# A change to a kernel

A Trainium2 kernel in Tile. Each change is traced through the code before it is run; then its result is given, and at the end why.

## The inputs

From the reference program:

~~~python
D_MODEL = 1024
BATCH = 1
SEQ = 512
DEPTH = 2
HEAD_DIM = 64
SWA_Q_HEADS = 8
SWA_KV_HEADS = 2
SWA_G = SWA_Q_HEADS // SWA_KV_HEADS
DSA_Q_HEADS = 8
DSA_KV_HEADS = 1
DSA_G = DSA_Q_HEADS // DSA_KV_HEADS
IDX_HEADS = 8
IDX_DIM = 32
TOPK_MAX = 256
WINDOW = 128
BLOCK = 128
ROPE_THETA = 10000.0
PLE_DIM = 256
MIX_WIDTH = (SWA_Q_HEADS + DSA_Q_HEADS) * HEAD_DIM
D_FF = -(-(8 * D_MODEL) // (3 * 256)) * 256
DN_ALPHA = (2 * DEPTH) ** 0.25
DN_BETA = (8 * DEPTH) ** -0.25
LN_EPS = 1e-5
NEG = -1e30
IN_SIZES = (SWA_Q_HEADS * HEAD_DIM, SWA_KV_HEADS * HEAD_DIM, SWA_KV_HEADS * HEAD_DIM,
            DSA_Q_HEADS * HEAD_DIM, DSA_KV_HEADS * HEAD_DIM, DSA_KV_HEADS * HEAD_DIM,
            IDX_HEADS * IDX_DIM, IDX_DIM, IDX_HEADS)
IN_COLS = sum(IN_SIZES)
kernel_name = "hymba_swa_sink_dsa_deepnorm_ple"
_drawn_inputs = setup_inputs
def setup_inputs(seed: int = 0) -> dict:
    key = jax.random.key(seed)
    ks = jax.random.split(key, 20)
    nrm = lambda k, shape, scale: jax.random.normal(k, shape, jnp.float32) * scale
    L = DEPTH
    offs = jax.random.randint(ks[2], (BATCH, 1), 0, 1024)
    positions = (offs + jnp.arange(SEQ)[None, :]).astype(jnp.int32)
    return {
        "x": nrm(ks[0], (BATCH, SEQ, D_MODEL), 1.0),
        "p": nrm(ks[1], (DEPTH, BATCH, SEQ, PLE_DIM), 1.0),
        "positions": positions,
        "ln_in_g": 1.0 + nrm(ks[3], (D_MODEL,), 0.02),
        "ln_in_b": nrm(ks[4], (D_MODEL,), 0.02),
        "w_in": nrm(ks[5], (L, D_MODEL, IN_COLS), D_MODEL ** -0.5),
        "attn_sinks": nrm(ks[6], (L, SWA_Q_HEADS), 0.5),
        "idx_k_g": 1.0 + nrm(ks[7], (L, IDX_DIM), 0.02),
        "idx_k_b": nrm(ks[8], (L, IDX_DIM), 0.02),
        "w_o": nrm(ks[9], (L, MIX_WIDTH, D_MODEL), DN_BETA * MIX_WIDTH ** -0.5),
        "ln1_g": 1.0 + nrm(ks[10], (L, D_MODEL), 0.02),
        "ln1_b": nrm(ks[11], (L, D_MODEL), 0.02),
        "w_gu": nrm(ks[12], (L, D_MODEL, 2 * D_FF), D_MODEL ** -0.5),
        "w_down": nrm(ks[13], (L, D_FF, D_MODEL), DN_BETA * D_FF ** -0.5),
        "w_pg": nrm(ks[14], (L, D_MODEL, D_MODEL), D_MODEL ** -0.5),
        "w_pp": nrm(ks[15], (L, PLE_DIM, D_MODEL), DN_BETA * PLE_DIM ** -0.5),
        "ln2_g": 1.0 + nrm(ks[16], (L, D_MODEL), 0.02),
        "ln2_b": nrm(ks[17], (L, D_MODEL), 0.02),
    }
def setup_inputs(seed=0):
    import zlib
    import numpy as np
    out = dict(_drawn_inputs(seed))
    spreads = {}
    factors = {'ln_in_g': 2.79, 'attn_sinks': 22.689, 'idx_k_g': 8.0, 'idx_k_b': 8.0, 'ln_in_b': 2.898}
    for name, (base, spread) in spreads.items():
        noise = np.random.default_rng([zlib.crc32(name.encode()), seed]).standard_normal(out[name].shape)
        drawn = base * np.exp(spread * noise) if base else spread * noise
        out[name] = __import__('jax').numpy.asarray(drawn.astype(out[name].dtype))
    for name, factor in factors.items():
        out[name] = (out[name] * factor).astype(out[name].dtype)
    return out
~~~

## The kernel

This version passes the check below. Lines that stand in the diff are not repeated here, as marked.

~~~python
import math
from contextlib import ExitStack
import numpy as np
import concourse.bass as bass
import concourse.tile as tile
from concourse import mybir
from concourse._compat import with_exitstack
F32 = mybir.dt.float32
F32R = mybir.dt.float32r
I32 = mybir.dt.int32
AF = mybir.ActivationFunctionType
OP = mybir.AluOpType
L = 2
S = 512
D = 1024
NT = S // 128
KT = D // 128
HD = 64
NH = 8
IH = 8
ID = 32
TOPK = 128
FF = 2816
PD = 256
EPS = 1e-5
ALPHA = (2 * L) ** 0.25
NEG = -1e30
TAKEN = -3e38
# ... lines 29 to 36 stand in the diff
        self.now = 0.0
        self.held = []
    def later(self, delay, fn):
        self.held.append((self.now + delay, fn))
    def tick(self, cost):
        self.now += cost
        while self.held and self.held[0][0] <= self.now:
            self.held.pop(0)[1]()
    def flush(self):
        while self.held:
            self.held.pop(0)[1]()
    def run(self, *streams):
        live = [[0.0, n, g, r] for n, (g, r) in enumerate(streams)]
        while live:
            live.sort(key=lambda e: e[:2])
            for e in live:
                try:
                    c = next(e[2])
                except StopIteration:
                    live.remove(e)
                    break
                if c is not None:
                    c, pace = c if isinstance(c, tuple) else (c, c)
                    e[0] += pace / e[3]
                    self.tick(c)
                    break
            else:
                assert self.held, "every stream waits"
                self.held.pop(0)[1]()
@with_exitstack
def hybrid_kernel(ctx: ExitStack, tc: tile.TileContext, x, p, positions, ln_in_g, ln_in_b, w_in,
                  attn_sinks, idx_k_g, idx_k_b, w_o, ln1_g, ln1_b, w_gu, w_down, w_pg, w_pp,
                  ln2_g, ln2_b, inv_freq, out):
    nc = tc.nc
    PE, V, A, G, SP = nc.tensor, nc.vector, nc.scalar, nc.gpsimd, nc.sync
    const = ctx.enter_context(tc.tile_pool(name="const", bufs=1))
    wst = ctx.enter_context(tc.tile_pool(name="wst", bufs=3))
# ... lines 74 to 84 stand in the diff
        return slots.tile([128, 512], dt, name="slot", tag="slot")
    def t2k(dt=F32):
        return tmp.tile([128, 512], dt, name="t2k", tag="t2k")
    def sm(n, name):
        return small.tile([128, n], F32, name=name, tag=name)
    def bcast_row(dst, src_ap, off, n):
# ... lines 91 to 99 stand in the diff
        b_t = const.tile([128, D], F32, name="lnb", tag="lnb")
        bcast_row(g_t, g_ap, off, D)
# ... lines 102 to 107 stand in the diff
    def rows(w, k, a, c0, c1):
        return w[k * 128:(k + a) * 128, c0:c1]
    GROUPS = ((0, 6), (6, FF // 256))
    for l in range(L):
        for k in range(0, KT, 2):
            plan(2, rows(w_in[l], k, 2, QI, NIN))
        for k in range(0, KT, 2):
            plan(2, rows(w_in[l], k, 2, KA, KA + 256), rows(w_in[l], k, 2, KB, KB + 128))
        for c in (QA, QA + 256, QB, QB + 256):
            for k in range(0, KT, 4):
                plan(4, rows(w_in[l], k, 4, c, c + 256))
        for k0 in (0, 4):
            for h in range(2):
                for k in range(k0, k0 + 4, 2):
                    plan(2, rows(w_o[l], k, 2, h * 512, (h + 1) * 512))
        for lo, hi in GROUPS:
            for f in range(lo, hi):
                for c in (f * 256, FF + f * 256):
                    for k in range(0, KT, 4):
                        plan(4, rows(w_gu[l], k, 4, c, c + 256))
            for h in range(2):
                for f in range(lo, hi):
                    plan(2, rows(w_down[l], 2 * f, 2, h * 512, (h + 1) * 512))
        for h in range(2):
            for k in range(0, KT, 2):
                plan(2, rows(w_pg[l], k, 2, h * 512, (h + 1) * 512), extra=h == 1)
            plan(2, rows(w_pp[l], 0, 2, h * 512, (h + 1) * 512), extra=h == 1)
    wst_live, w_live = {}, {}
    W_AHEAD, ST_AHEAD = 5, 3
    wpos = dict(dma=0, split=0, use=0, room=W_AHEAD)
    def w_pump():
        while True:
            go = False
            if wpos["dma"] < len(wq) and wpos["dma"] < wpos["split"] + ST_AHEAD:
                a, cols, _ = wq[wpos["dma"]]
                n = sum(ap.shape[1] for ap in cols)
                st = wst.tile([128, 1024], F32, name="wst", tag="wst")
                sv = st[:, :a * n].rearrange("p (a n) -> p a n", a=a)
                o = 0
                for ap in cols:
                    SP.dma_start(sv[:, :, o:o + ap.shape[1]], ap.rearrange("(a p) n -> p a n", p=128))
                    o += ap.shape[1]
                wst_live[wpos["dma"]] = st
                wpos["dma"] += 1
                go = True
            if wpos["split"] < wpos["dma"] and (wpos["room"] or wq[wpos["split"]][2]):
                i = wpos["split"]
                a, cols, extra = wq[i]
                n = sum(ap.shape[1] for ap in cols)
                st = wst_live.pop(i)
                if extra:
                    w = [[slot() for _ in range(a)] for _ in range(2)]
                    for k in range(a):
                        A.copy(w[0][k], st[:, k * n:(k + 1) * n])
                        V.tensor_tensor(w[1][k], st[:, k * n:(k + 1) * n], w[0][k], OP.subtract)
                    w_live[i] = w
                else:
                    wpos["room"] -= 1
                    w = wsp.tile([128, 2, 1024], F32R, name="wsp", tag="wsp")
                    A.copy(w[:, 0, :a * n], st[:, :a * n])
                    G.tensor_tensor(w[:, 1, :a * n], st[:, :a * n], w[:, 0, :a * n], OP.subtract)
                    w = w[:, :, :a * n].rearrange("p s (a n) -> p s a n", a=a)
                    w_live[i] = [[w[:, r, k] for k in range(a)] for r in range(2)]
                wpos["split"] += 1
                go = True
            if not go:
                return
    def w_take():
        i = wpos["use"]
        wpos["use"] += 1
        assert i in w_live, (i, wpos)
        return w_live.pop(i)
    def w_rel():
# ... lines 181 to 186 stand in the diff
        PE.matmul(o, sl, mh, start=False, stop=stop)
    jp = const.tile([128, 128], I32, name="jp")
    G.iota(jp, pattern=[[1, 128]], base=0, channel_multiplier=-1)
    idf = const.tile([128, 128], F32, name="idf")
    V.tensor_scalar(idf, jp, 0.0, None, op0=OP.is_equal)
    idr = const.tile([128, 128], F32R, name="idr")
    V.tensor_copy(idr, idf)
    causal = const.tile([128, S], F32, name="causal")
    G.memset(causal[:, :S - 128], 0.0)
    V.tensor_scalar(causal[:, S - 128:], jp, 0.0, NEG, op0=OP.is_gt, op1=OP.mult)
    win = const.tile([128, 256], F32, name="win")
    V.tensor_scalar(win[:, :128], jp, 0.0, NEG, op0=OP.is_le, op1=OP.mult)
# ... lines 199 to 226 stand in the diff
        rs = rstd_of(mv[:, 1:2])
        nm = sm(1, "lnm")
        V.scalar_tensor_tensor(nm, mv[:, 0:1], -1.0, rs, op0=OP.mult, op1=OP.mult)
        c = slice(512, D)
        A.activation(xt[t][:, c], xt[t][:, c], AF.Identity, bias=nm, scale=rs)
# ... lines 232 to 240 stand in the diff
        ts = slice(t * 128, (t + 1) * 128)
        for j in range(KT // 4):
            ps = bank("tp", 2)
            for i in range(4):
                k = 4 * j + i
                PE.transpose(ps[:, i * 128:(i + 1) * 128], xt[t][:, k * 128:(k + 1) * 128], idf)
# ... lines 247 to 260 stand in the diff
    sin64 = const.tile([128, NT, 64], F32, name="sin64")
    cos32 = const.tile([128, NT, 32], F32, name="cos32")
    sin32 = const.tile([128, NT, 32], F32, name="sin32")
    def split_bits(v, bits):
        e = math.floor(math.log2(abs(v)))
        q = 2.0 ** (e - bits + 1)
        return math.floor(v / q) * q
    def rotary():
# ... lines 269 to 309 stand in the diff
    def turn(dst, src, n):
        ps = bank("tp", 2, F32R)
        for i in range(n):
            PE.transpose(ps[:, i * 128:(i + 1) * 128], src[:, i * 128:(i + 1) * 128], idr)
        A.copy(dst, ps[:, :n * 128])
    ALL = ((0, 1), (2, 3))
    TAIL = ((0, 1), (2,), (3,))
    def tok(t):
        return slice(t * 128, (t + 1) * 128)
    def from_f(t, k):
        return fh[:, k, tok(t)], fl[:, k, tok(t)]
    def take(n):
        return [w_take() for _ in range(n)]
    def project(ws, n, blocks, lhs, done, last, nk=KT):
        a = nk // len(ws)
        ps = [acc() for _ in blocks]
        for k in range(nk):
            wh, wl = (ws[k // a][r][k % a] for r in range(2))
            for i, t in enumerate(blocks):
                xh, xl = lhs(t, k)
                mm3(ps[i][:, :n], xh, xl, wh, wl, k == 0, k == nk - 1)
            if last and k % a == a - 1:
                w_rel()
            yield 3 * len(blocks) * 0.218 * n / 512
        for i, t in enumerate(blocks):
            done(t, ps[i])
    for l in range(L):
        kT = {(c, s): slot() for c in range(3) for s in range(2)}
# ... lines 338 to 354 stand in the diff
                V.tensor_scalar(wi[t], ps[:, 288:296], IH ** -0.5 * ID ** -0.5, None, op0=OP.mult)
                qs = [slot(), slot()]
                r1 = ps[:, :256].rearrange("p (n d) -> p n d", n=IH)
# ... lines 358 to 365 stand in the diff
                ready.add(("i", t))
                order.tick(0.6)
            order.later(D_GI, turns)
        def kv_out(t, ps):
            vt[t] = slot(F32)
            G.memset(vt[t][:, :448], 0.0)
            kss = []
            for c0, n, o in ((0, 2, 0), (2, 1, 256)):
                ks = slot()
                kv = ks[:, :n * 256].rearrange("p (n s u d) -> p n s u d", n=n, s=2, u=2)
                rope(ps[:, o:o + n * 64].rearrange("p (n d) -> p n d", n=n), t, n, HD, kv[:, :, 0], kv[:, :, 1], 2)
                for i in range(n):
                    v = o + (n + i) * 64
                    A.copy(vt[t][:, 64 + 128 * (c0 + i):128 * (c0 + i + 1)], ps[:, v:v + 64])
                kss.append((c0, n, ks))
            def turns():
                for c0, n, ks in kss:
                    pt = bank("tp", 2, F32R)
                    for i in range(2 * n):
                        PE.transpose(pt[:, i * 128:(i + 1) * 128], ks[:, i * 128:(i + 1) * 128], idr)
                    for i in range(2 * n):
                        A.copy(kT[c0 + i // 2, i % 2][:, tok(t)], pt[:, i * 128:(i + 1) * 128])
                ready.add(("k", t))
                order.tick(0.4)
            order.later(D_K, turns)
        def q_out(kind, g):
            def f(t, ps):
                qs = slot()
                qv = qs.rearrange("p (n s d) -> p n s d", n=4, s=2)
                rope(ps[:, :256].rearrange("p (n d) -> p n d", n=4), t, 4, HD, qv[:, :, 0], qv[:, :, 1], 1)
                def turns():
                    qo = slot()
                    turn(qo, qs, 4)
                    qT[kind, t, g] = qo
                    ready.add((kind, t, g))
                    order.tick(0.3)
                order.later(D_Q, turns)
            return f
        def wait(*keys):
            while not all(k in ready for k in keys):
# ... lines 406 to 412 stand in the diff
                    ps = bank("sc", 2)
                    PE.matmul(ps[:, :nk], qiT[t, h // 4][:, (h % 4) * 128:(h % 4 + 1) * 128], kiT[:, :nk],
                              start=True, stop=True)
                    r = t2k()
                    A.activation(r[:, :nk], ps[:, :nk], AF.Relu)
                    V.scalar_tensor_tensor(work[t], r[:, :nk], wi[t][:, h:h + 1],
                                           causal[:, S - nk:] if h == 0 else work[t], op0=OP.mult, op1=OP.add)
                    yield 0.22 * nk / 512, IDX_PACE
                ready.add(("w", t))
        def topk():
            for t in range(1, NT):
                yield from wait(("w", t))
                w = work[t]
                for _ in range(TOPK // 8):
                    m8 = sm(8, "m8")
                    V.max(m8, w)
                    V.match_replace(w, m8, w, TAKEN)
                    yield 1e-3
                V.tensor_scalar(w, w, TAKEN / 2, NEG, op0=OP.is_gt, op1=OP.mult)
                ready.add(("s", t))
        def scores(kind, t, g, st):
            if kind == "a":
                k0, nk, c = max(0, t - 1) * 128, (256 if t else 128), g
                mask = win if t else win[:, 128:]
                yield from wait((kind, t, g), *[("k", b) for b in range(max(2, t + 1))])
            else:
                k0, nk, c = 0, (t + 1) * 128, 2
                yield from wait((kind, t, g), *[("k", b) for b in range(max(2, t + 1))], *[("s", t)] * (t > 0))
# ... lines 441 to 447 stand in the diff
                    ps, e = bank("sc", 2), t2k()
                o = j % per * nn
                for s in range(2):
# ... lines 451 to 465 stand in the diff
                A.activation(ek, ek, AF.Exp)
# ... lines 467 to 473 stand in the diff
            c = g if kind == "a" else 2
            o = acc()[:, :256].rearrange("p (a n) -> p a n", a=2)
            pts = {}
            if kind == "b":
                yield from wait("x read")
            def pv(b):
                for u in range(2):
                    f = 64 + 128 * c - 64 * u
                    PE.matmul(o, vt[b0 + b][:, f:f + 128], pts[b][:, u], start=b == 0 and u == 0,
                              stop=b == nb - 1 and u == 1)
            for b in range(nb):
                ps = bank("tp", 2)
                for j in range(4):
                    PE.transpose(ps[:, j * 128:(j + 1) * 128], es[j][:, b * 128:(b + 1) * 128], idf)
                pt = t2k()
                A.copy(pt, ps)
                pts[b] = pt.rearrange("p (a u n) -> p u a n", a=2, u=2)
                yield 0.44
                if b:
                    pv(b - 1)
                    yield 0.87
            pr = bank("tp", 2)
            for a in range(2):
                PE.transpose(pr[:, a * 128:(a + 1) * 128], rb[:, a * 128:(a + 1) * 128], idf)
            tt = t2k()
            rr, of = (tt[:, i * 256:(i + 1) * 256].rearrange("p (a n) -> p a n", a=2) for i in range(2))
            A.copy(rr, pr[:, :256].rearrange("p (a n) -> p a n", a=2))
            yield 0.44
            pv(nb - 1)
            yield 0.87
            V.tensor_tensor(of, o, rr, OP.mult)
            if kind == "a":
                m = ma[t, g] = slot().rearrange("p (s a n) -> p s a n", s=2, a=2)
                hi, lo = m[:, 0], m[:, 1]
            else:
                k = 4 + 2 * g
                hi, lo = fh[:, k:k + 2, tok(t)], fl[:, k:k + 2, tok(t)]
            A.copy(hi, of)
            G.tensor_tensor(lo, of, hi, OP.subtract)
            ready.add(("m" + kind, t, g))
        units = [("a", t, g) for g in range(2) for t in range(NT)] + [("b", t, g) for t in range(NT) for g in range(2)]
        def attention():
            st = {}
            for i in range(len(units) + AHEAD):
                gs = []
                if i < len(units):
                    st[i] = []
                    gs.append(scores(*units[i], st[i]))
                if i >= AHEAD:
                    gs.append(values(*units[i - AHEAD], st.pop(i - AHEAD)))
                while gs:
                    none = True
                    for g in list(gs):
                        try:
                            c = next(g)
                        except StopIteration:
                            gs.remove(g)
                            none = False
                            continue
                        if c is not None:
                            none = False
                            yield c
                    if none:
                        yield None
        def res_out(h, scale, norm=None, stat=False):
            c = slice(h * 512, (h + 1) * 512)
            def f(t, ps):
                if scale is None:
                    V.tensor_tensor(xt[t][:, c], ps, xt[t][:, c], OP.add)
                else:
                    V.scalar_tensor_tensor(xt[t][:, c], xt[t][:, c], scale, ps, op0=OP.mult, op1=OP.add)
                if stat:
                    ln_stats(t, h)
                if norm is not None:
                    ln_apply(t, norm)
            return f
        def from_ma(t, k):
            m = ma[t, k // 2]
            return m[:, 0, k % 2], m[:, 1, k % 2]
        def queries(kind, g):
            ws = take(2)
            for b in ALL:
                yield from project(ws, 256, b, from_f, q_out(kind, g), b is ALL[-1])
# ... lines 557 to 562 stand in the diff
                yield from project(ws, 296, (t,), from_f, gi_out, t == 3)
            ws = take(4)
            for b in ALL:
                yield from project(ws, 384, b, from_f, kv_out, b is ALL[-1])
            for q in QS[:NSTART]:
                yield from queries(*q)
        def rest():
            for q in QS[NSTART:]:
                yield from queries(*q)
            ready.add("x read")
            yield from wait(*[("ma", t, g) for t in range(NT) for g in range(2)])
            for h in range(2):
                ws = take(2)
                for b in ALL:
                    yield from project(ws, 512, b, from_ma, res_out(h, ALPHA), b is ALL[-1], 4)
        order.run((start(), 1.0), (index(), 1.0))
        order.run((rest(), R_MAIN), (attention(), 1.0), (topk(), R_TOP))
        order.flush()
        load_gb(("1", l), ln1_g, ln1_b, l * D)
        wo = [take(2), take(2)]
        def last_o():
            for b in TAIL:
                for h in range(2):
                    yield from project(wo[h], 512, b, lambda t, k: from_f(t, k + 4),
                                       res_out(h, None, ("1", l) if h == 1 else None, True), b is TAIL[-1], 4)
        order.run((last_o(), 1.0))
        load_gb(("2", l), ln2_g, ln2_b, l * D)
        def gate_up(first):
            ps = {}
            ws = take(4)
            if first:
                to_features(0)
                to_features(1)
            for r in ((0, 256), (256, 512)) if first else ((0, 512),):
                for j in range(2):
                    for f in range(2):
                        if (j, f) not in ps:
                            ps[j, f] = acc()
                    for k in range(KT):
                        wh, wl = (ws[2 * j + k // 4][s][k % 4] for s in range(2))
                        for f in range(2):
                            fs = slice(f * 128, (f + 1) * 128)
                            mm3(ps[j, f][:, r[0]:r[1]], wh[:, fs], wl[:, fs],
                                fh[:, k, r[0]:r[1]], fl[:, k, r[0]:r[1]], k == 0, k == KT - 1)
                        if r[1] == 512 and k % 4 == 3:
                            w_rel()
                    if first and r[0] == 0:
                        to_features(2 + j)
            hs = []
            for f in range(2):
                a, b = t2k(), t2k()
                A.activation(a, ps[0, f], AF.Silu)
                V.tensor_tensor(b, ps[1, f], a, OP.mult)
                h = [slot(), slot()]
                A.copy(h[0], b)
                V.tensor_tensor(h[1], b, h[0], OP.subtract)
                hs.append(h)
            return hs
        for gi, (lo, hi) in enumerate(GROUPS):
            hs = []
            for f in range(lo, hi):
                hs += gate_up(f == 0)
                if gi == 1 and f == lo:
                    pT = {}
                    for k in range(2):
                        ps = bank("tp", 2)
                        for t in range(NT):
                            o = t % 2 * 256 + k * 128
                            PE.transpose(ps[:, tok(t)], pin[t // 2][:, o:o + 128], idf)
                        pT[k] = [slot(), slot()]
                        A.copy(pT[k][0], ps)
                        V.tensor_tensor(pT[k][1], ps, pT[k][0], OP.subtract)
            if gi == 0:
                pin = [slot(F32), slot(F32)]
                for i in range(2):
                    SP.dma_start(pin[i].rearrange("p (t n) -> p t n", t=2),
                                 p[l, 0, i * 256:(i + 1) * 256].rearrange("(t p) n -> p t n", p=128))
            for h in range(2):
                ps = [acc() for _ in range(NT)]
                n = len(hs)
                for j in range(n):
                    if j % 2 == 0:
                        w = w_take()
                    for t in range(NT):
                        mm3(ps[t], hs[j][0][:, tok(t)], hs[j][1][:, tok(t)], w[0][j % 2], w[1][j % 2],
                            j == 0, j == n - 1)
                    if j % 2 == 1:
                        w_rel()
                for t in range(NT):
                    res_out(h, ALPHA if gi == 0 else None)(t, ps[t])
        wg = [take(5) if h == 0 else None for h in range(2)]
        for b in TAIL:
            for h in range(2):
                if wg[h] is None:
                    wg[h] = take(5)
                ws = wg[h]
                c = slice(h * 512, (h + 1) * 512)
                ps = [acc() for _ in b]
                pq = [bank("sc", 2) for _ in b]
                for k in range(KT):
                    w = ws[k // 2]
                    for i, t in enumerate(b):
                        mm3(ps[i], *from_f(t, k), w[0][k % 2], w[1][k % 2], k == 0, k == KT - 1)
                    if b is TAIL[-1] and h == 0 and k % 2 == 1:
                        w_rel()
                for k in range(2):
                    w = ws[4]
                    for i, t in enumerate(b):
                        mm3(pq[i], pT[k][0][:, tok(t)], pT[k][1][:, tok(t)], w[0][k], w[1][k], k == 0, k == 1)
                if b is TAIL[-1] and h == 0:
                    w_rel()
                for i, t in enumerate(b):
                    a = t2k()
                    A.activation(a, ps[i], AF.Sigmoid)
                    V.tensor_tensor(a, pq[i], a, OP.mult)
# ... lines 678 to 686 stand in the diff
        if l < L - 1:
            to_features(2)
_INS = ["x", "p", "positions", "ln_in_g", "ln_in_b", "w_in", "attn_sinks", "idx_k_g", "idx_k_b", "w_o",
        "ln1_g", "ln1_b", "w_gu", "w_down", "w_pg", "w_pp", "ln2_g", "ln2_b"]
def kernel(**inputs):
    import concourse.bacc as _bacc
    from concourse.bass_utils import run_bass_kernel_spmd as _run
    nc = _bacc.Bacc("TRN2", target_bir_lowering=False, num_devices=1)
    arrays, args = {}, []
    ins = [(n, np.ascontiguousarray(np.asarray(inputs[n]))) for n in _INS]
    inv = np.concatenate([THETA ** -(np.arange(h, dtype=np.float32) / np.float32(h)).astype(np.float64)
                          for h in (HD // 2, ID // 2)]).astype(np.float32)
    for name, a in ins + [("inv_freq", inv)]:
# ... lines 700 to 706 stand in the diff
~~~

## The check

Each version is built for the chip and then run in the instruction-level simulator with its race detector on. The run must end, and the outputs must be finite and agree with the reference within bounds. A version can fail by a data race, a semaphore race, a deadlock, NaN or inf, wrong values, a read of memory that it has not written, or a refusal by the build. The simulator fills memory that was never written with NaN and refuses most reads of bytes that still belong to an earlier tile. Tile gives a tile its slot at its first write; tiles of one tag take their slots in the order in which the code first writes them, while other ready work may be reordered; a deadlock over slots is found when the kernel is built. The race detector takes semaphore waits and drains, with what follows from them, as order. Queue order serves between TensorE's matmuls and transposes, except in the row-tile case below; on another engine it does not order a compute instruction's write after an earlier compute instruction's read, whatever the distance. It also counts as data races, when nothing orders them, two engines on one PSUM bank and 32-partition quadrant, reads included; two matmuls from different row tiles of one tiling mode into one bank and quadrant; and two Pool instructions in which different Q7 cores both read or both write the same 16 partitions, the cores being counted from each operand's start partition. A wait on an engine's compute instruction covers its earlier compute instructions. Most reads of SBUF or PSUM bytes last written under another tensor's name are refused, padding included.

## Change 1, to the kernel above

~~~diff
--- before.py
+++ after.py
@@ -29,8 +29,8 @@
 THETA = 10000.0
 QA, KA, QB, KB, QI, NIN = 0, 512, 768, 1280, 1408, 1704
 NSLOT, NTMP = 28, 12
-D_GI, D_K, D_Q, AHEAD = 8.0, 7.0, 7.0, 2
-IDX_PACE, NSTART, R_MAIN, R_TOP = 1.2, 2, 0.6, 2e-3
+D_GI, D_K, D_Q, AHEAD = 10.0, 9.0, 9.0, 2
+IDX_PACE, NSTART, R_MAIN, R_TOP = 1.2, 2, 0.7, 1e-3
 QS = [("a", 0), ("a", 1), ("b", 0), ("b", 1)]
 class Order:
     def __init__(self):
@@ -74,11 +74,11 @@
     wsp = ctx.enter_context(tc.tile_pool(name="wsp", bufs=5))
     slots = ctx.enter_context(tc.tile_pool(name="slots", bufs=NSLOT))
     tmp = ctx.enter_context(tc.tile_pool(name="tmp", bufs=NTMP))
-    small = ctx.enter_context(tc.tile_pool(name="small", bufs=6))
+    small = ctx.enter_context(tc.tile_pool(name="small", bufs=4))
     psum = ctx.enter_context(tc.tile_pool(name="psum", bufs=1, space=bass.MemoryType.PSUM))
     order = Order()
     def bank(tag, bufs, dt=F32):
-        return psum.tile([128, 512], dt, name=tag, tag=tag, bufs=bufs)
+        return psum.tile([128, 512], dt, name="bank", tag="bank", bufs=8)
     def acc():
         return bank("acc", 4)
     def slot(dt=F32R):
@@ -91,9 +91,14 @@
         SP.dma_start(dst, bass.AP(tensor=src_ap.tensor, offset=src_ap.offset + off, ap=[[0, 128], [1, n]]))
     xt = []
     for t in range(NT):
-        a = const.tile([128, D], F32, name=f"x{t}")
-        SP.dma_start(a, x[0, t * 128:(t + 1) * 128, :])
-        xt.append(a)
+        xt.append(const.tile([128, D], F32, name=f"x{t}"))
+    def load_x(t):
+        SP.dma_start(xt[t], x[0, t * 128:(t + 1) * 128, :])
+    load_x(0)
+    posi = const.tile([128, NT], I32, name="posi")
+    SP.dma_start(posi, bass.AP(tensor=positions.tensor, offset=positions.offset, ap=[[1, 128], [128, NT]]))
+    invf = const.tile([128, 48], F32, name="invf")
+    bcast_row(invf, inv_freq, 0, 48)
     gb = {}
     def load_gb(key, g_ap, b_ap, off):
         g_t = const.tile([128, D], F32, name="lng", tag="lng")
@@ -102,6 +107,7 @@
         bcast_row(b_t, b_ap, off, D)
         gb[key] = (g_t, b_t)
     load_gb("in", ln_in_g, ln_in_b, 0)
+    load_x(1)
     wq = []
     def plan(a, *cols, extra=False):
         wq.append((a, cols, extra))
@@ -181,6 +187,8 @@
         wpos["room"] += 1
         w_pump()
     w_pump()
+    load_x(2)
+    load_x(3)
     def mm3(o, sh, sl, mh, ml, start, stop):
         PE.matmul(o, sh, mh, start=start, stop=False)
         PE.matmul(o, sh, ml, start=False, stop=False)
@@ -199,28 +207,33 @@
     V.tensor_copy(win[:, 128:], causal[:, S - 128:])
     sink = const.tile([128, L, NH], F32, name="sink")
     bcast_row(sink.rearrange("p a b -> p (a b)"), attn_sinks, 0, L * NH)
+    nsink = const.tile([128, L, NH], F32, name="nsink")
+    V.tensor_scalar(nsink, sink, -1.0, None, op0=OP.mult)
     ikg = const.tile([128, L, ID], F32, name="ikg")
     ikb = const.tile([128, L, ID], F32, name="ikb")
     bcast_row(ikg.rearrange("p a b -> p (a b)"), idx_k_g, 0, L * ID)
     bcast_row(ikb.rearrange("p a b -> p (a b)"), idx_k_b, 0, L * ID)
     def rstd_of(var, n=1):
-        v = sm(1, "lnv")
-        s = sm(1, "lns")
-        t = sm(1, "lnt")
+        v = sm(n, f"lnv{n}")
+        s = sm(n, f"lns{n}")
+        t = sm(n, f"lnt{n}")
         V.tensor_scalar(v, var, EPS, None, op0=OP.add)
-        V.tensor_scalar(t.bitcast(I32), v.bitcast(I32), 1, None, op0=OP.logical_shift_right)
-        V.tensor_scalar(s.bitcast(I32), t.bitcast(I32), -1.0, float(0x5F3759DF), op0=OP.mult, op1=OP.add)
+        V.tensor_scalar(s.bitcast(I32), v.bitcast(I32), -0.5, float(0x5F3759DF), op0=OP.mult, op1=OP.add)
+        V.tensor_scalar(v, v, -0.5, None, op0=OP.mult)
         for _ in range(3):
-            V.scalar_tensor_tensor(t, s, s, v, op0=OP.mult, op1=OP.mult)
-            V.tensor_scalar(t, t, -0.5, 1.5, op0=OP.mult, op1=OP.add)
-            V.tensor_tensor(s, s, t, OP.mult)
+            if n == 1:
+                V.scalar_tensor_tensor(t, s, s, v, op0=OP.mult, op1=OP.mult)
+            else:
+                V.tensor_tensor(t, s, s, OP.mult)
+                V.tensor_tensor(t, t, v, OP.mult)
+            V.scalar_tensor_tensor(s, t, 1.5, s, op0=OP.add, op1=OP.mult)
         return s
     stats = {}
     def ln_stats(t, h):
         if h == 0:
             stats[t] = small.tile([128, 2, 6], F32, name="bst", tag="bst")
         V.bn_stats(stats[t][:, h, :], xt[t][:, h * 512:(h + 1) * 512])
-    def ln_apply(t, key):
+    def ln_apply(t, key, last=False):
         g_t, b_t = gb[key]
         mv = sm(2, "bmv")
         V.bn_aggr(mv, stats.pop(t))
@@ -232,9 +245,13 @@
         c = slice(0, 512)
         V.scalar_tensor_tensor(xt[t][:, c], xt[t][:, c], mv[:, 0:1], g_t[:, c], op0=OP.subtract, op1=OP.mult)
         V.scalar_tensor_tensor(xt[t][:, c], xt[t][:, c], rs, b_t[:, c], op0=OP.mult, op1=OP.add)
+        if last:
+            SP.dma_start(out[0, t * 128:(t + 1) * 128, c], xt[t][:, c])
         c = slice(512, D)
         V.tensor_tensor(xt[t][:, c], xt[t][:, c], g_t[:, c], OP.mult)
-        G.tensor_tensor(xt[t][:, c], xt[t][:, c], b_t[:, c], OP.add)
+        (V if last else G).tensor_tensor(xt[t][:, c], xt[t][:, c], b_t[:, c], OP.add)
+        if last:
+            SP.dma_start(out[0, t * 128:(t + 1) * 128, c], xt[t][:, c])
     fh = const.tile([128, KT, S], F32R, name="fh")
     fl = const.tile([128, KT, S], F32R, name="fl")
     def to_features(t):
@@ -247,14 +264,11 @@
             pv = ps.rearrange("p (a n) -> p a n", a=4)
             A.copy(fh[:, 4 * j:4 * j + 4, ts], pv)
             V.tensor_tensor(fl[:, 4 * j:4 * j + 4, ts], pv, fh[:, 4 * j:4 * j + 4, ts], OP.subtract)
-    for t in range(NT):
+    def ln_in(t):
         for h in range(2):
             ln_stats(t, h)
         ln_apply(t, "in")
-    posi = const.tile([128, NT], I32, name="posi")
-    SP.dma_start(posi, bass.AP(tensor=positions.tensor, offset=positions.offset, ap=[[1, 128], [128, NT]]))
-    invf = const.tile([128, 48], F32, name="invf")
-    bcast_row(invf, inv_freq, 0, 48)
+    ln_in(0)
     posf = const.tile([128, NT], F32, name="posf")
     V.tensor_copy(posf, posi)
     cos64 = const.tile([128, NT, 64], F32, name="cos64")
@@ -269,41 +283,44 @@
         n = NT * 48
         ang, kk, aa = t2k(), t2k(), t2k()
         a3 = ang[:, :n].rearrange("p (t f) -> p t f", t=NT)
-        V.tensor_tensor(a3, posf[:, :, None].to_broadcast([128, NT, 48]),
+        G.tensor_tensor(a3, posf[:, :, None].to_broadcast([128, NT, 48]),
                         invf[:, None, :].to_broadcast([128, NT, 48]), OP.mult)
         magic = 1.5 * 2.0 ** 23
         for period, bits, terms in ((2 * math.pi * 4096, 7, 6), (2 * math.pi, 11, 4)):
-            V.tensor_scalar(kk[:, :n], ang[:, :n], 1.0 / period, magic, op0=OP.mult, op1=OP.add)
-            V.tensor_scalar(kk[:, :n], kk[:, :n], magic, None, op0=OP.subtract)
+            G.tensor_scalar(kk[:, :n], ang[:, :n], 1.0 / period, magic, op0=OP.mult, op1=OP.add)
+            G.tensor_scalar(kk[:, :n], kk[:, :n], magic, None, op0=OP.subtract)
             rest = period
             for i in range(terms):
                 c = split_bits(rest, bits) if i < terms - 1 else float(np.float32(rest))
                 rest -= c
-                V.scalar_tensor_tensor(ang[:, :n], kk[:, :n], -c, ang[:, :n], op0=OP.mult, op1=OP.add)
+                G.scalar_tensor_tensor(ang[:, :n], kk[:, :n], -c, ang[:, :n], op0=OP.mult, op1=OP.add)
         lim = 3.1415925
-        V.tensor_scalar(ang[:, :n], ang[:, :n], lim, -lim, op0=OP.min, op1=OP.max)
-        V.tensor_scalar(kk[:, :n], ang[:, :n], -1.0, None, op0=OP.mult)
-        V.tensor_tensor(kk[:, :n], kk[:, :n], ang[:, :n], OP.max)
-        V.tensor_scalar(kk[:, :n], kk[:, :n], -1.0, math.pi / 2, op0=OP.mult, op1=OP.add)
+        G.tensor_scalar(ang[:, :n], ang[:, :n], lim, -lim, op0=OP.min, op1=OP.max)
         A.activation(aa[:, :n], ang[:, :n], AF.Sin)
-        A.activation(kk[:, :n], kk[:, :n], AF.Sin)
+        A.activation(kk[:, :n], ang[:, :n], AF.Sin, scale=0.5)
+        G.tensor_tensor(kk[:, :n], kk[:, :n], kk[:, :n], OP.mult)
+        G.tensor_scalar(kk[:, :n], kk[:, :n], -2.0, 1.0, op0=OP.mult, op1=OP.add)
         s3 = aa[:, :n].rearrange("p (t f) -> p t f", t=NT)
         c3 = kk[:, :n].rearrange("p (t f) -> p t f", t=NT)
         for c_t, s_t, f0, h in ((cos64, sin64, 0, 32), (cos32, sin32, 32, 16)):
-            V.tensor_copy(c_t[:, :, :h], c3[:, :, f0:f0 + h])
-            V.tensor_copy(c_t[:, :, h:], c3[:, :, f0:f0 + h])
-            V.tensor_copy(s_t[:, :, h:], s3[:, :, f0:f0 + h])
-            V.tensor_scalar(s_t[:, :, :h], s3[:, :, f0:f0 + h], -1.0, None, op0=OP.mult)
+            G.tensor_copy(c_t[:, :, :h], c3[:, :, f0:f0 + h])
+            G.tensor_copy(c_t[:, :, h:], c3[:, :, f0:f0 + h])
+            G.tensor_copy(s_t[:, :, h:], s3[:, :, f0:f0 + h])
+            G.tensor_scalar(s_t[:, :, :h], s3[:, :, f0:f0 + h], -1.0, None, op0=OP.mult)
     rotary()
-    def rope(src, t, n, d, hi, lo, dup):
+    def rope(src, t, n, d, hi, lo, dup, each=False):
         h = d // 2
         c_t, s_t = (cos64, sin64) if d == 64 else (cos32, sin32)
+        if each:
+            c_t, s_t = c_t[:, t:t + n], s_t[:, t:t + n]
+        else:
+            c_t, s_t = (q[:, t, None, :].to_broadcast([128, n, d]) for q in (c_t, s_t))
         t1 = t2k()[:, :n * d].rearrange("p (n d) -> p n d", n=n)
         t2 = t2k()[:, :n * d].rearrange("p (n d) -> p n d", n=n)
-        V.tensor_tensor(t1, src, c_t[:, t, None, :].to_broadcast([128, n, d]), OP.mult)
-        V.tensor_tensor(t2[:, :, :h], src[:, :, h:], s_t[:, t, None, :h].to_broadcast([128, n, h]), OP.mult)
-        V.tensor_tensor(t2[:, :, h:], src[:, :, :h], s_t[:, t, None, h:].to_broadcast([128, n, h]), OP.mult)
-        G.tensor_tensor(t1, t1, t2, OP.add)
+        V.tensor_tensor(t1, src, c_t, OP.mult)
+        V.tensor_tensor(t2[:, :, :h], src[:, :, h:], s_t[:, :, :h], OP.mult)
+        V.tensor_tensor(t2[:, :, h:], src[:, :, :h], s_t[:, :, h:], OP.mult)
+        V.tensor_tensor(t1, t1, t2, OP.add)
         s = t1 if dup == 1 else t1[:, :, None, :].to_broadcast([128, n, dup, d])
         A.copy(hi, s)
         G.tensor_tensor(lo, s, hi, OP.subtract)
@@ -338,17 +355,16 @@
         kiT = slot()
         qiT, qT, work, wi, vt, ma = {}, {}, {}, {}, {}, {}
         ready = set()
+        kin, kmv = {}, {}
         def gi_out(t, ps):
-            st, mv = sm(6, "kst6"), sm(2, "kmv")
+            u = t % 2
+            if u == 0:
+                kin[t] = sm(2 * ID, "kin").rearrange("p (u d) -> p u d", u=2)
+                kmv[t] = sm(4, "kmv").rearrange("p (u d) -> p u d", u=2)
+            st = sm(6, "kst6")
+            A.copy(kin[t - u][:, u], ps[:, 256:288])
             V.bn_stats(st, ps[:, 256:288])
-            V.bn_aggr(mv, st)
-            rs = rstd_of(mv[:, 1:2])
-            kn = sm(ID, "kn")
-            V.scalar_tensor_tensor(kn, ps[:, 256:288], mv[:, 0:1], ikg[:, l], op0=OP.subtract, op1=OP.mult)
-            V.scalar_tensor_tensor(kn, kn, rs, ikb[:, l], op0=OP.mult, op1=OP.add)
-            ks = slot()
-            iv = ks[:, :128].rearrange("p (s u d) -> p s u d", s=2, u=2)
-            rope(kn[:, None, :], t, 1, ID, iv[:, None, 0], iv[:, None, 1], 2)
+            V.bn_aggr(kmv[t - u][:, u], st)
             qs = []
             if t > 0:
                 wi[t] = small.tile([128, IH], F32, name="wi", tag="wi", bufs=4)
@@ -358,8 +374,20 @@
                 for j in range(2):
                     qv = qs[j].rearrange("p (n u s d) -> p n u s d", n=4, u=2, s=2)
                     rope(r1[:, 4 * j:4 * j + 4], t, 4, ID, qv[:, :, :, 0], qv[:, :, :, 1], 2)
+            if u == 1:
+                t0 = t - 1
+                kn, mv = kin[t0], kmv[t0]
+                rs = rstd_of(mv[:, :, 1], 2)
+                for i in range(2):
+                    V.scalar_tensor_tensor(kn[:, i], kn[:, i], mv[:, i, 0:1], ikg[:, l], op0=OP.subtract, op1=OP.mult)
+                    V.scalar_tensor_tensor(kn[:, i], kn[:, i], rs[:, i:i + 1], ikb[:, l], op0=OP.mult, op1=OP.add)
+                ks = slot()
+                iv = ks[:, :256].rearrange("p (t s u d) -> p t s u d", t=2, s=2, u=2)
+                rope(kn, t0, 2, ID, iv[:, :, 0], iv[:, :, 1], 2, each=True)
             def turns():
-                turn(kiT[:, tok(t)], ks, 1)
+                if u == 1:
+                    turn(kiT[:, t0 * 128:(t + 1) * 128], ks, 2)
+                    ready.add(("ki", t0))
                 for j, q in enumerate(qs):
                     qiT[t, j] = slot()
                     turn(qiT[t, j], q, 4)
@@ -406,7 +434,7 @@
                 yield None
         def index():
             for t in range(1, NT):
-                yield from wait(*[("i", b) for b in range(t + 1)])
+                yield from wait(("i", t), *[("ki", b) for b in range(0, t + 1, 2)])
                 nk = (t + 1) * 128
                 work[t] = const.tile([128, nk], F32, name=f"work{t}", tag=f"work{t}")
                 for h in range(IH):
@@ -441,7 +469,7 @@
                 mask = work[t] if t else causal[:, S - 128:]
             nn = max(nk, 256)
             per = 512 // nn
-            mx, ng, sums = sm(4, "mx"), sm(4, "ng"), sm(4, "sums")
+            ng, sums = sm(4, "ng"), sm(4, "sums")
             es = []
             for j in range(4):
                 if j % per == 0:
@@ -451,15 +479,14 @@
                     PE.matmul(ps[:, o:o + nn], qT[kind, t, g][:, j * 128:(j + 1) * 128], kT[c, s][:, k0:k0 + nn],
                               start=(s == 0), stop=(s == 1))
                 es.append(e[:, o:o + nk])
-                V.tensor_tensor_reduce(es[j], ps[:, o:o + nk], mask, HD ** -0.5, -3e38, op0=OP.add, op1=OP.max,
-                                       accum_out=mx[:, j:j + 1])
+                V.tensor_tensor_reduce(es[j], ps[:, o:o + nk], mask, -HD ** -0.5, 3e38, op0=OP.add, op1=OP.min,
+                                       accum_out=ng[:, j:j + 1])
                 yield 0.44 * nn / 512
             if kind == "a":
                 sk = sink[:, l, 4 * g:4 * g + 4]
-                V.tensor_tensor(mx, mx, sk, OP.max)
-            V.tensor_scalar(ng, mx, -1.0, None, op0=OP.mult)
+                V.tensor_tensor(ng, ng, nsink[:, l, 4 * g:4 * g + 4], OP.min)
             for j in range(4):
-                A.activation(es[j], es[j], AF.Exp, bias=ng[:, j:j + 1], scale=1.0, accum_out=sums[:, j:j + 1])
+                A.activation(es[j], es[j], AF.Exp, bias=ng[:, j:j + 1], scale=-1.0, accum_out=sums[:, j:j + 1])
             if kind == "a":
                 ek = sm(4, "ek")
                 V.tensor_tensor(ek, sk, ng, OP.add)
@@ -467,7 +494,7 @@
                 V.tensor_tensor(sums, sums, ek, OP.add)
             V.reciprocal(sums, sums)
             rb = small.tile([128, 256], F32, name="rb", tag="rb", bufs=3)
-            V.tensor_copy(rb.rearrange("p (j d) -> p j d", j=4), sums[:, :, None].to_broadcast([128, 4, 64]))
+            G.tensor_copy(rb.rearrange("p (j d) -> p j d", j=4), sums[:, :, None].to_broadcast([128, 4, 64]))
             st.extend([es, rb, k0 // 128, nk // 128])
         def values(kind, t, g, st):
             es, rb, b0, nb = st
@@ -557,6 +584,8 @@
         def start():
             ws = take(4)
             for t in range(NT):
+                if l == 0 and t > 0:
+                    ln_in(t)
                 if l == 0 or t == 3:
                     to_features(t)
                     yield 0.9
@@ -678,9 +707,7 @@
                     V.tensor_tensor(xt[t][:, c], xt[t][:, c], a, OP.add)
                     ln_stats(t, h)
                     if h == 1:
-                        ln_apply(t, ("2", l))
-                        if l == L - 1:
-                            SP.dma_start(out[0, tok(t), :], xt[t])
+                        ln_apply(t, ("2", l), l == L - 1)
             if l < L - 1 and b == (2,):
                 to_features(0)
                 to_features(1)
@@ -700,7 +727,7 @@
         arrays[f"in_{name}_dram"] = a
         args.append(nc.dram_tensor(f"in_{name}_dram", a.shape, mybir.dt.from_np(a.dtype), kind="ExternalInput").ap())
     o = nc.dram_tensor("out_0_dram", (1, S, D), F32, kind="ExternalOutput").ap()
-    with tile.TileContext(nc) as tc:
+    with tile.TileContext(nc, schedule_with_timeline_sim=True) as tc:
         hybrid_kernel(tc, *args, o)
     r = _run(nc, [arrays], core_ids=[0])
     return r.results[0]["out_0_dram"]
~~~

### Trace

1. The hunks, in order.
- Constants: `D_GI, D_K, D_Q` become 10, 9, 9; `R_MAIN` 0.7; `R_TOP` 1e-3. Only emission order moves.
- Pools: `small` 6 to 4 bufs; every PSUM tile takes tag "bank", bufs=8.
- `load_x`, `posi`, `invf` DMAs move.
- `nsink` is added; `rstd_of` gains width n and a new integer step.
- `ln_apply` gets `last`, with two half-row output DMAs; `ln_in(t)` replaces the loop.
- `rotary` moves to Pool, with cosine from a half-angle sine.
- `rope` gets `each`; its add moves from Pool to VectorE.
- `gi_out` pairs two token blocks (`kin`, `kmv`); `index` waits on "ki".
- `scores` stores negated logits; `rb` is written by Pool.
- `start` calls `ln_in`; the last output DMA goes; the scheduler flag is set.

2. PSUM tag. Can one tag of 8 deadlock? The calls show "acc" 4, "tp" 2, "sc" 2: 8 banks of 2 KiB, and a [128, 512] F32 tile fills one. By program order: `gate_up` holds 4 accumulators and one transpose tile in `to_features`; the down projection holds 4; the last projection holds `ps` 2 plus `pq` 2; the attention run holds 2 project accumulators, one score tile, `o` and one transpose tile. All are at or below 8, so executing in program order always finds a bank, and first writes are granted in that order.

3. Bank contents. A bank may now pass from a transpose to an accumulation. The first matmul has `start=True` (`k == 0`, `s == 0`, `b == 0 and u == 0`). The Trainium skill's PSUM page says that such a matmul clears the written bits over bank and quadrants and overwrites. In `scores` with nn=256, j=1's start clears bits of j=0's half, whose group has already stopped, and data stays. Reads cover only written columns: nk ≤ nn, and `pr[:, :256]` is filled by two transposes. Closed.

4. `small` at 4. `ng` and `sums` are held inside one `scores` generator, and attention runs one at a time. `bst` has at most two live, for blocks 0 and 1 of `TAIL`. `kin` and `kmv` live for one pair. `wi` keeps its own 4 for t=1..3. `rb` keeps 3. No tag needs a fifth.

5. `slots`, 28, under the new delays. First layer part, layer 1 costs: `gi_out` at about 3, 6, 9 and 13; turns for t=1 near 16, for t=3 near 23. `kv_out` block 0 near 26, its turns near 35. Before block 1's turns the mix is at most kiT 1, qiT 4, vt 4, ks 8 and kT 6: 23. In the second run, kT 6 and vt 4, "a" queries plus `ma` at most 8 (a query is scored before its `ma` is written), "b" queries whether `qs` or `qo` 8, and one extra during a turn: 27. This second bound does not depend on the delays.

6. `tmp`, 12. For i at ("b", 3, 0): es of two earlier units hold 8, then e1, pt0, e2, pt1 make 12, and e3 is a thirteenth. Does it stick? `pv(0)` reads pt0 and does not depend on e3; its `o` needs a bank only. With e3 and e4 waiting, the held banks are two score tiles, a transpose tile, `o` and two project accumulators, below 8. So `pv(0)` frees pt0 for e3, `pv(1)` frees pt1 for e4, and the b=2 transposes free the old es for pt2. The rest stream by then uses `res_out`, which takes no `tmp`. Not a cycle.

7. Stream waits. `index` t=2 now needs ("ki", 0) and ("ki", 2); the second is added by t=3's turns. `range(0, t + 1, 2)` gives 0 for t=1 and 0, 2 for t=2 and 3. All keys are even t0 values that `ready.add(("ki", t0))` adds. If all streams wait, `run` pops a held turn. `start` never waits on `index`.

8. The pair in `gi_out`. For t=1: u=1, t0=0; `A.copy(kin[t - u][:, u], ...)` has filled both rows and `bn_aggr` both of `kmv`. `mv[:, :, 1]` is [128, 2], as is `v`. `iv` is [128, 2, 2, 2, 32]; `iv[:, :, 0]` is [128, 2, 2, 32], which matches t1 broadcast with dup=2. `turn(kiT[:, 0:256], ks, 2)` transposes columns 0-127 for block 0 and 128-255 for block 1. ScalarE and VectorE both read this PSUM bank; they are reads inside one tile, which the scheduler's bank tracker serialises, so no collision. For u=0, `ks` and `t0` are unused under the `if u == 1`.

9. `rope`. With `each`, `cos32[:, t0:t0+2]` is [128, 2, 32]; otherwise the broadcast is [128, n, d], then sliced to halves. The generator expression is unpacked before either name is rebound. Values are unchanged.

10. `rstd_of`. `-0.5 * int(v) + 0x5F3759DF`: int(v) is near 1.06e9, and VectorE computes in fp32, rounding to about 64 units of a 23-bit mantissa. The seed is unharmed. Then v becomes -0.5v, t = s²·v, s = (t + 1.5)·s: Newton's step, three times. n=2 writes the same with `tensor_tensor`. Correct.

11. Scores. es = -(ps + mask)/8, with masked entries +1.25e29; the min is -max of the true logits. `min` with `nsink` includes the sink. Exp of -es + ng is logit minus max, at most 0; masked gives 0. `ek` is sk + ng, also at most 0. The form scales after the add; were the mask added after the scale, masked entries would be the minimum. The operand order `mask, -HD ** -0.5, 3e38, op0=OP.add, op1=OP.min` reads as scale on the op0 result. Finite.

12. `rotary` on Pool. All operands are SBUF F32 starting at partition 0, so each Q7 core keeps its own 16 partitions. Dependent Pool instructions need waits, which the scheduler emits. `ang` is clamped before both sines; 1 - 2·sin²(x/2) is cos x. Whether `scalar_tensor_tensor` is accepted on Pool the Trainium skill does not say; that remains the legality risk. `rb` on Pool reads SBUF only.

13. Input norm. `load_x(2)` and `load_x(3)` are emitted before `ln_in(2)` and `ln_in(3)` in `start`. `ln_in(t)` precedes `to_features(t)`. `load_gb(("1", 0), ...)` reuses tags lng and lnb only after `start` has emitted the last "in" read. `posi` and `invf` are loaded before `posf` and `rotary` read them.

14. Output. Columns 0-511 are sent after their last write, 512-1023 after VectorE's add; only `l == L - 1` passes `last`. All of `out` is covered. `nsink` is written after the `sink` load. Growth in `small` is offset by two fewer buffers per tag.

15. Weighing. No fault was found. The riskiest new access is the shared bank ring; "acc" 4, "tp" 2 and "sc" 2 summing to `bufs=8` closes it, with `start=True` for contents. What remains is acceptance of the Pool `scalar_tensor_tensor` and the scheduler flag by the build. The forecast is a pass.

Verdict before the run: it passes the check (chance of passing: 77 in 100).

### Result

The version was refused by the build.

~~~text
ValueError: I-185: Engine Pool is invalid for TensorScalarPtr instruction. Must be DVE. A scalar_tensor_tensor runs only on the Vector engine (DVE), and the compiler refuses the program. Use nc.vector.scalar_tensor_tensor
  line 731, in kernel: hybrid_kernel(tc, *args, o)
  line 310, in hybrid_kernel: rotary()
  line 296, in rotary: G.scalar_tensor_tensor(ang[:, :n], kk[:, :n], -c, ang[:, :n], op0=OP.mult, op1=OP.add)
~~~

## Trying a fix

Step 12 names this legality risk: line 296 in `rotary` calls `G.scalar_tensor_tensor`, the TensorScalarPtr that the message allows only on DVE. The change moved it from `V`. A repair needs the same multiply-add from accepted instructions; `G.tensor_scalar` into idle `aa`, then `G.tensor_tensor`, keeps the work on Pool.

~~~diff
--- before.py
+++ after.py
@@ -294,5 +294,6 @@
                 c = split_bits(rest, bits) if i < terms - 1 else float(np.float32(rest))
                 rest -= c
-                G.scalar_tensor_tensor(ang[:, :n], kk[:, :n], -c, ang[:, :n], op0=OP.mult, op1=OP.add)
+                G.tensor_scalar(aa[:, :n], kk[:, :n], -c, None, op0=OP.mult)
+                G.tensor_tensor(ang[:, :n], ang[:, :n], aa[:, :n], OP.add)
         lim = 3.1415925
         G.tensor_scalar(ang[:, :n], ang[:, :n], lim, -lim, op0=OP.min, op1=OP.max)
~~~

Both Pool forms already passed the build earlier in `rotary`, and no other printed Pool line uses `scalar_tensor_tensor`. The product reaches `aa` in fp32 and the sum in `ang` is unchanged; the later Sin overwrites `aa`. No tile is added, and all operands start at partition 0. The refusal stopped the build before most of the kernel, so a slot deadlock or an unaccepted later operation may still appear. A pass remains more likely than not. Chance of passing: 76 in 100.

The patched version passed the check.

The pass confirms that a TensorScalarPtr issued on Pool was the fault; the patched version was not run on a chip. The patch cures it: `aa` takes the product and `ang` the sum, and the whole of `rotary`'s arithmetic outside the two sines stays on Pool. It adds one instruction per term, so 20 Pool instructions replace 10. Moving the line back to `V` is another place to mend.

## Why change 1 failed

The rule is the builder's, given in its message: a `scalar_tensor_tensor` runs only on the Vector engine. Before the change the range-reduction line stood on `V`, which protected it. Operands in SBUF, their start partitions and the scheduler's waits do not bear on that rule.

The trace in hindsight. Step 12 found the right line, called it "the legality risk" and moved on; step 15 repeated the risk and still forecast a pass. The checks of operands and waits do not settle whether Pool has the instruction.

The printed code gave a warning. Outside `rotary`, every printed `scalar_tensor_tensor` is on `V`, while `G` carries only `tensor_tensor`, `tensor_copy`, `memset` and `iota`. That is a sign, not proof. A new engine and instruction pair with no support was reason to lower 77.

Step 15's "No fault was found" and its forecast of a pass did not hold; the bank ring, which it called the riskiest new access, played no part in the refusal. Step 14's "two fewer buffers per tag" does not hold for `wi` and `rb`, which set their own `bufs`. The patched version passed with the bank ring, the pools, the waits and the scheduler flag as the change left them, so the steps that found no fault there agree with that run, though none of them was tested alone.

To carry over. When a change moves a block from `V` to `G`, check each instruction name against what Pool accepts; `scalar_tensor_tensor` is refused there even when all operands are in SBUF.
